# A change to a kernel

A Trainium2 kernel in Tile. Each change is traced through the code before it is run; then its result is given, and at the end why.

## The inputs

From the reference program:

~~~python
D_MODEL = 1024
BATCH = 1
SEQ = 1024
DEPTH = 1
D_FF = 2816
ROPE_THETA = 10000.0
NORM_EPS = 1e-6
Q_BLOCK = 128
H_A = 8
Q_LORA = 384
KV_LORA = 256
D_NOPE = 64
D_ROPE_A = 32
D_V_A = 64
H_IDX = 8
D_IDX = 32
TOPK_MAX = 256
DIL_PAIRS = ((128, 1), (512, 4), (2048, 16))
N_GROUPS_B = 3
H_B = 4
D_HEAD_B = 64
N_MOD = 9
COLS = (Q_LORA, KV_LORA, D_ROPE_A, D_IDX, H_IDX, 3 * N_GROUPS_B * H_B * D_HEAD_B, 2 * D_MODEL)
D_IN = sum(COLS)
WIDTH_A = H_A * D_V_A
WIDTH_B = H_B * D_HEAD_B
kernel_name = "hybrid_dsa_dilated_macaron_block"
_drawn_inputs = setup_inputs
def setup_inputs(seed: int = 0) -> dict:
    key = jax.random.key(seed)
    ks = jax.random.split(key, 32)
    L, D = DEPTH, D_MODEL
    def nrm(k, shape, fan_in):
        return jax.random.normal(k, shape, jnp.float32) * (fan_in ** -0.5)
    def gain(k, shape):
        return 1.0 + 0.05 * jax.random.normal(k, shape, jnp.float32)
    x = jax.random.normal(ks[0], (BATCH, SEQ, D), jnp.float32)
    c = jax.random.normal(ks[1], (BATCH, D), jnp.float32)
    positions = (jax.random.randint(ks[2], (BATCH, 1), 0, 512, dtype=jnp.int32)
                 + jnp.arange(SEQ, dtype=jnp.int32)[None, :])
    return {
        "x": x,
        "c": c,
        "positions": positions,
        "w_mod": 0.5 * nrm(ks[3], (L, D, N_MOD * D), D),
        "b_mod": 0.01 * jax.random.normal(ks[4], (L, N_MOD * D), jnp.float32),
        "g_pre_ffn1": gain(ks[5], (L, D)),
        "w_gate1": nrm(ks[6], (L, D, D_FF), D),
        "w_up1": nrm(ks[7], (L, D, D_FF), D),
        "w_down1": nrm(ks[8], (L, D_FF, D), D_FF),
        "g_post_ffn1": gain(ks[9], (L, D)),
        "g_pre_mix": gain(ks[10], (L, D)),
        "w_in": nrm(ks[11], (L, D, D_IN), D),
        "g_cq": gain(ks[12], (L, Q_LORA)),
        "g_ckv": gain(ks[13], (L, KV_LORA)),
        "w_uq": nrm(ks[14], (L, Q_LORA, H_A, D_NOPE + D_ROPE_A), Q_LORA),
        "w_uk": nrm(ks[15], (L, KV_LORA, H_A, D_NOPE), KV_LORA),
        "w_uv": nrm(ks[16], (L, KV_LORA, H_A, D_V_A), KV_LORA),
        "w_iq": nrm(ks[17], (L, Q_LORA, H_IDX, D_IDX), Q_LORA),
        "w_up_a": nrm(ks[18], (L, WIDTH_A, D), WIDTH_A),
        "w_up_b": nrm(ks[19], (L, WIDTH_B, D), WIDTH_B),
        "w_o": nrm(ks[20], (L, D, D), D),
        "g_post_mix": gain(ks[21], (L, D)),
        "g_pre_ffn2": gain(ks[22], (L, D)),
        "w_gate2": nrm(ks[23], (L, D, D_FF), D),
        "w_up2": nrm(ks[24], (L, D, D_FF), D),
        "w_down2": nrm(ks[25], (L, D_FF, D), D_FF),
        "g_post_ffn2": gain(ks[26], (L, D)),
    }
def setup_inputs(seed=0):
    import zlib
    import numpy as np
    out = dict(_drawn_inputs(seed))
    spreads = {}
    factors = {'b_mod': 3.125,
     'g_pre_ffn1': 4.202,
     'g_post_ffn1': 5.709,
     'g_pre_mix': 2.928,
     'g_cq': 4.743,
     'g_ckv': 4.034,
     'g_post_mix': 3.76,
     'g_pre_ffn2': 5.512,
     'g_post_ffn2': 7.714}
    for name, (base, spread) in spreads.items():
        noise = np.random.default_rng([zlib.crc32(name.encode()), seed]).standard_normal(out[name].shape)
        drawn = base * np.exp(spread * noise) if base else spread * noise
        out[name] = __import__('jax').numpy.asarray(drawn.astype(out[name].dtype))
    for name, factor in factors.items():
        out[name] = (out[name] * factor).astype(out[name].dtype)
    return out
~~~

## The kernel

This version passes the check below. Parts that the changes do not touch are left out, as marked.

~~~python
import math
from itertools import cycle
from contextlib import ExitStack
import numpy as np
import concourse.bass as bass
import concourse.tile as tile
from concourse import mybir
from concourse._compat import with_exitstack
F32 = mybir.dt.float32
F32R = mybir.dt.float32r
BF = mybir.dt.bfloat16
I32 = mybir.dt.int32
F16 = mybir.dt.float16
AF = mybir.ActivationFunctionType
ALU = mybir.AluOpType
PSUM = bass.MemoryType.PSUM
DRAM = bass.MemoryType.DRAM
D = 1024
S = 1024
DFF = 2816
P = 128
EPS = 1e-6
NB = DFF // 256
LOOK = 3
EARLY = 5
NPT, NAP = 6, 6
NEG = -1.0e30
THETA = 10000.0
def f(t):
    return t.bitcast(F32)
class Layer:
    def __init__(self, ctx, tc, aps):
# ... lines 33 to 35 left out
        ep = lambda name, bufs=1, **k: ctx.enter_context(tc.tile_pool(name=name, bufs=bufs, **k))
# ... lines 37 to 39 left out
        self.ident = self.const.tile([P, P], F32, name="ident")
# ... lines 41 to 43 left out
        self.ones = self.const.tile([P, P], F32R, name="ones")
        self.onef = self.const.tile([P, P], F32, name="onef")
        nc.gpsimd.memset(self.onef, 1.0)
        nc.vector.tensor_copy(self.ones, self.onef)
        self.identr = self.const.tile([P, P], F32R, name="identr")
        nc.vector.tensor_copy(self.identr, self.ident)
        self.mo = "tr"
        self.zero = self.const.tile([P, 1], F32, name="zero")
        nc.gpsimd.memset(self.zero, 0.0)
        self.rows = self.dram.tile([9, D], F32, name="rows")
        self.x1 = self.dram.tile([S, D], F32, name="x1")
    def raw(self, shape, name, dt=F32):
        return self.rawp.tile(shape, dt, name=name, tag="raw")
    def bank(self, name, tag="tr"):
        if tag in self.turns:
            tag = next(self.turns[tag])
        return self.ps.tile([P, 512], F32, name=name, tag=tag, bufs=2 if tag in ("pj", "tr") else 1)
    def split(self, hi, lo, src):
        self.nc.scalar.copy(hi, src)
        self.nc.vector.tensor_sub(lo, src, f(hi))
    def psplit(self, hi, lo, src):
        self.nc.scalar.copy(hi, src)
        self.nc.gpsimd.tensor_tensor(lo, src, f(hi), op=ALU.subtract)
    def rsqrt(self, out, ss, n, inv_n, role="a", E=None):
        E = E or self.nc.gpsimd
        v, y, t = (self.const.tile([P, n], F32, name=f"rs_{k}", tag=f"rs_{role}{k}", bufs=3) for k in "vyt")
        E.tensor_scalar(v, ss, -0.5 * inv_n, -0.5 * EPS, op0=ALU.mult, op1=ALU.add)
        E.tensor_scalar(y.bitcast(I32), v.bitcast(I32), -0.5, float(0x5F375A86 - 2 ** 22 - 2 ** 30),
                        op0=ALU.mult, op1=ALU.add)
        for it in range(3):
            r = y if it < 2 else out
            if n == 1:
                E.tensor_scalar(t, y, y, v, op0=ALU.mult, op1=ALU.mult)
                E.tensor_scalar(r, t, 1.5, y, op0=ALU.add, op1=ALU.mult)
            else:
                E.tensor_mul(t, y, y)
                E.tensor_mul(t, t, v)
                E.tensor_scalar(t, t, 1.5, None, op0=ALU.add)
                E.tensor_mul(r, y, t)
    def mm3(self, out, ah, al, bh, bl, start, stop):
        mm = self.nc.tensor.matmul
        mm(out, ah, bh, start=start, stop=False)
        mm(out, al, bh, start=False, stop=False)
        mm(out, ah, bl, start=False, stop=stop)
    def new_hT(self, name):
        r = []
        for h in range(2):
            r.append((self.big.tile([P, 8, 512], F32R, name=f"{name}h{h}", tag="big"),
                      self.big.tile([P, 8, 512], F32R, name=f"{name}l{h}", tag="big")))
        return r
    def emit_hT(self, hT, half, srcs, sh, tags=("tr",), ds=range(8)):
        nc = self.nc
        hi, lo = hT[half]
        for d in ds:
            b = self.bank(f"tr{d}", tag=tags[d % len(tags)])
            for j in range(4):
                nc.tensor.transpose(b[:, j * P:(j + 1) * P], srcs[j][:, d * P:(d + 1) * P], self.ident)
            nc.scalar.activation(hi[:, d, :], b, AF.Identity, bias=sh[:, d:d + 1])
            nc.vector.scalar_tensor_tensor(lo[:, d, :], b, sh[:, d:d + 1], f(hi[:, d, :]),
                                           op0=ALU.add, op1=ALU.subtract)
    def start_mod(self, tmp):
        nc, i = self.nc, self.i
        vr, self.vc = tmp[0:32, 0:P], tmp[:, P:P + 32]
        self.scol = self.const.tile([P, 8], F32, name="scol")
# ... lines 108 to 116 left out
    def mod_first(self, q, a, sh, acc, pool):
        nc, i = self.nc, self.i
        for k in range(8):
            r = pool.tile([P, 2, 256], F32, name=f"wm{k}", tag="wm")
# ... lines 121 to 131 left out
        t = self.const.tile([P, 4], F32, name="mct")
# ... lines 133 to 136 left out
        nc.vector.tensor_tensor(a[:, sl], a[:, sl], vc[:, 2, sl], op=ALU.add)
    def mod_rest(self, tile_, rows, vs):
        nc, i = self.nc, self.i
        gains = {4: "g_pre_mix", 7: "g_pre_ffn2", 2: "g_post_ffn1", 5: "g_post_mix", 8: "g_post_ffn2"}
        for v in vs:
            for h in range(2):
                c0 = v * D + h * 512
                acc = tile_("macc", F32)
                for k in range(8):
                    r = tile_("wr", F32)
                    nc.sync.dma_start(r, i["w_mod"][0, k * P:(k + 1) * P, c0:c0 + 512])
                    if k == 4:
                        bt, gt = rows[0][0:1, :], rows[1][0:1, :]
                        nc.sync.dma_start(bt, i["b_mod"][0:1, c0:c0 + 512])
                        if v in gains:
                            nc.sync.dma_start(gt, i[gains[v]][0:1, h * 512:(h + 1) * 512])
                    if k == 0:
                        nc.vector.tensor_scalar(acc, r, self.scol[:, 0:1], None, op0=ALU.mult)
                    else:
                        nc.vector.scalar_tensor_tensor(acc, r, self.scol[:, k:k + 1], acc, op0=ALU.mult, op1=ALU.add)
                    if k == 7:
                        ah, al = tile_("mah", F32R), tile_("mal", F32R)
                        self.split(ah, al, acc)
                    yield
                b = self.bank("mo", tag=self.mo)
                nc.tensor.matmul(b, self.ones, ah, start=True, stop=False)
                nc.tensor.matmul(b, self.ones, al, start=False, stop=True)
                if v in (4, 7):
                    nc.vector.scalar_tensor_tensor(bt, b[0:1, :], 1.0, bt, op0=ALU.add, op1=ALU.add)
                    nc.vector.tensor_mul(bt, bt, gt)
                else:
                    nc.vector.tensor_add(bt, b[0:1, :], bt)
                    if v in gains:
                        nc.vector.scalar_tensor_tensor(bt, bt, 1.0 if v == 5 else 0.5, gt, op0=ALU.mult, op1=ALU.mult)
                nc.sync.dma_start(self.rows[v:v + 1, h * 512:(h + 1) * 512], bt)
                yield
    def mod_cols(self, op, a, sh):
        nc, i = self.nc, self.i
        cols = self.const.tile([P, 5, 8], F32, name="cols")
        col = lambda x: x.rearrange("(k p) -> p k", p=P)
        for j, src in enumerate((i["b_mod"][0, 6 * D:7 * D], i["b_mod"][0, 7 * D:8 * D], i["g_pre_ffn2"][0])):
            nc.sync.dma_start(cols[:, j], col(src))
        for v in (7, 6):
            for h in range(2):
                c0 = v * D + h * 512
                t = op.tile([P, 2, 512], F32, name="macc", tag="p1", bufs=1)
                acc = t[:, 0]
                for kk in range(4):
                    r = op.tile([P, 2, 512], F32, name="wr", tag="p0", bufs=3)
                    nc.sync.dma_start(r, i["w_mod"][0, kk * 256:(kk + 1) * 256, c0:c0 + 512]
                                      .rearrange("(k p) f -> p k f", p=P))
                    for k in range(2):
                        o = r[:, k] if kk + k else acc
                        nc.scalar.activation(o, r[:, k], AF.Copy, scale=self.scol[:, 2 * kk + k:2 * kk + k + 1])
                        if kk + k:
                            nc.gpsimd.tensor_tensor(acc, acc, o, op=ALU.add)
                    yield
                m = op.tile([P, 2, 512], F32R, name="mah", tag="p0", bufs=3)
                self.psplit(m[:, 0], m[:, 1], acc)
                yield
                b = self.bank("mo", tag="gg")
                for l in range(2):
                    nc.tensor.matmul(b, self.ones, m[:, l], start=l == 0, stop=l == 1)
                nc.scalar.copy(t[0:1, 1], b[0:1, :])
                nc.sync.dma_start(self.rows[v:v + 1, h * 512:(h + 1) * 512], t[0:1, 1])
                yield
            nc.sync.dma_start(cols[:, 10 - v], col(self.rows[v]))
        nc.vector.tensor_tensor(sh, cols[:, 4], cols[:, 0], op=ALU.add)
        nc.vector.scalar_tensor_tensor(a, cols[:, 3], 1.0, cols[:, 1], op0=ALU.add, op1=ALU.add)
        nc.vector.tensor_tensor(a, a, cols[:, 2], op=ALU.mult)
    def turn(self, ys, d, sh, a=None):
        b = self.bank(f"tr{d}")
        for j in range(4):
            self.nc.tensor.transpose(b[:, j * P:(j + 1) * P], ys[:, j, d * P:(d + 1) * P], self.ident)
        t = ys[:, :, d * P:(d + 1) * P]
        b = b.rearrange("p (j q) -> p j q", j=4)
        if a is None:
            self.nc.vector.tensor_scalar(t, b, sh[:, d:d + 1], None, op0=ALU.add)
        elif d % 2:
            self.nc.vector.tensor_scalar(t, b, a[:, d:d + 1], sh[:, d:d + 1], op0=ALU.mult, op1=ALU.add)
        else:
            self.nc.scalar.activation(t, b, AF.Identity, bias=sh[:, d:d + 1], scale=a[:, d:d + 1])
        return t
    def vsplit(self, v, k, src, split):
        v = v[:, :, k].rearrange("p l (j q) -> p l j q", j=4)
        split(v[:, 0], v[:, 1], src)
    def first_half(self, V, y0, ds, sh, a=None):
        for d in ds:
            t = self.turn(y0, d, sh, a)
            self.vsplit(V[d // 4], d % 4, t, self.psplit if a is not None and d % 2 else self.split)
    def second_half(self, V, ys, sh, new, a=None):
        nc = self.nc
        c = lambda h, d: ys[h][:, :, d * P:(d + 1) * P]
# ... lines 230 to 248 left out
    def gate_up(self, W, raws, pools, V, wg, wu, ad):
# ... lines 250 to 252 left out
        def load(b, dh):
            for m, w in enumerate((wg, wu)):
                r = full[b, m, dh] = next(raws).tile([P, 4, 256], F32, name=f"rw{m}{dh}", tag="raw")
                nc.sync.dma_start(r, w[0, dh * 512:(dh + 1) * 512, b * 256:(b + 1) * 256]
                                  .rearrange("(k p) f -> p k f", p=P))
        def prep(b, i):
            if b in early and i < 2:
                for m, w in enumerate((wg, wu)):
                    r = self.raw([P, 4, P], f"re{m}{i}")
                    nc.sync.dma_start(r, w[0, i * 512:(i + 1) * 512, b * 256:b * 256 + P]
                                      .rearrange("(k p) f -> p k f", p=P))
                    cut(b, i, m, r)
                return
            for dh in range(2):
                if (b, 0, dh) not in full:
                    load(b, dh)
            for m in range(2):
                a11, a21, a12, a22 = (q(full[b, m, dh], j) for dh in range(2) for j in range(2))
                if i == 2:
                    if b == 0 and "s0" in pools:
                        s1 = pools["s0"][m].rearrange("p (k f) -> p k f", k=4)
                    else:
                        s1 = pools["s"].tile([P, 4, P], F32, name=f"s1{m}", tag=f"s1{m}", bufs=1)
                    tiles[b, 9, m] = s1
                    nc.gpsimd.tensor_tensor(s1, a21, a22, op=ALU.add)
                    nc.gpsimd.tensor_tensor(a21, a11, a21, op=ALU.subtract)
                    nc.gpsimd.tensor_tensor(a11, s1, a11, op=ALU.subtract)
                    nc.gpsimd.tensor_tensor(a12, a12, a11, op=ALU.subtract)
                cut(b, i, m, tiles[b, 9, m] if i == 5 else (a11, a12, a11, a21, a22, None, a12)[i])
            if i in (3, 6) and b + 1 < NB and b + 1 not in early:
                load(b + 1, i // 6)
        def cut(b, i, m, src):
            hi, lo = var[b, i, m] = [W.tile([P, 4, P], F32R, name=f"w{n}{m}", tag="w") for n in "hl"]
            (self.psplit if i == 5 or b in early and i == 0 else self.split)(hi, lo, src)
        def operands(b, i, x):
            out = lambda n, t: nc.sync.dma_start(ad[n, b], t)
            sub = lambda E, o, x, y: E.tensor_tensor(o, x, y, op=ALU.subtract)
            if i == 1:
                tiles[b, "21"] = x
                if b in early:
                    out(7, x[1])
                return
            if i != 1:
                tiles[b, {4: "22", 5: "12", 6: "11"}[i]] = x
                out({4: 1, 5: 2, 6: 0}[i], x[1])
            if i == 4:
                if b in early:
                    t = pools["p1"].tile([P, 2, 512], F32, name="p1", tag="p1", bufs=1)
                    nc.sync.dma_start(t[:, 1], ad[7, b])
                    tiles[b, "21"] = [t[:, 0], t[:, 1]]
                nc.gpsimd.tensor_tensor(x[0], tiles[b, "21"][1], x[1], op=ALU.add)
                out(3, x[0])
            if i == 6:
                (s1, _), (s3, a21), (s4, a12), (s2, a11) = (tiles[b, n] for n in ("22", "21", "12", "11"))
                sub(nc.gpsimd, s2, s1, a11)
                out(4, s2)
                sub(nc.vector, s3, a11, a21)
                out(5, s3)
                sub(nc.gpsimd, s4, a12, s2)
                out(6, s4)
        prepped = set()
        def opening(ks):
            for b in range(3):
# ... lines 316 to 323 left out
                if ks[-1] == 3:
                    t = pools["p0"].tile([P, 2, 512], F32, name="p0", tag="p0", bufs=3)
# ... lines 326 to 328 left out
        def steps(order, filler=None, ahead=()):
# ... lines 330 to 333 left out
            for s, (b, i) in enumerate(order):
# ... lines 335 to 338 left out
                for m in range(2):
# ... lines 340 to 344 left out
                    if m == 0 and i < 4:
                        if i == 0 and b in early and b > 2:
                            tiles[b, i] = [pools["x"].tile([P, 512], F32, name="px", tag="wr", bufs=4) for _ in range(2)]
                        else:
                            t = pools[f"p{i}"].tile([P, 2, 512], F32, name=f"p{i}", tag=f"p{i}", bufs=1 if i else 3)
# ... lines 350 to 364 left out
                if filler is not None and b > 2:
                    next(filler, None)
            for x in ahead:
                prep(*x)
                prepped.add(x)
        return steps
    def evac(self, junk, b, y, g, acc):
        self.nc.scalar.activation(junk, b, AF.Square, accum_out=acc)
        self.nc.vector.tensor_tensor(y, b, g, op=ALU.mult)
    def down(self, Ws, raws, wd, T, ad, y, G, junk, ss, post, nlate, filler=None):
# ... lines 375 to 379 left out
        C = lambda r, c, t: y[2 - r][:, t, dsl[c - 1]]
        sq = lambda r, c, t: ss[4 * (2 - r) + t][:, c - 1:c]
        add = lambda o, x, b, op=ALU.add: nc.vector.tensor_tensor(o, x, b, op=op)
        def normed(r, c, t, E):
            nc.scalar.activation(junk(), C(r, c, t), AF.Square, accum_out=sq(r, c, t))
            E.tensor_tensor(C(r, c, t), C(r, c, t), G[:, dsl[c - 1]], op=ALU.mult)
        def o1(b, t):
            nc.scalar.copy(C(1, 1, t), b)
        def o7(b, t):
            add(C(2, 1, t), C(1, 1, t), b)
        def o6(b, t):
            add(C(1, 2, t), C(1, 1, t), b)
            add(C(2, 1, t), C(2, 1, t), b)
        def o5(b, t):
            add(C(1, 2, t), C(1, 2, t), b)
            add(C(2, 2, t), C(2, 1, t), b)
            normed(2, 2, t, nc.vector)
        def o4(b, t):
            add(C(2, 1, t), C(2, 1, t), b, ALU.subtract)
            normed(2, 1, t, nc.vector)
        def o2(b, t):
            add(C(1, 1, t), C(1, 1, t), b)
            normed(1, 1, t, nc.vector)
        def o3(b, t):
            add(C(1, 2, t), C(1, 2, t), b)
            normed(1, 2, t, nc.vector)
# ... lines 406 to 408 left out
        bg = iter(())
        for n, (A, B, end) in enumerate(prods):
# ... lines 411 to 414 left out
            def mul(t, j, w, a):
                ts = slice(t * P, (t + 1) * P)
                self.mm3(bk[t], a[0][:, ts], a[1][:, ts], w[0], w[1], j == 0, j == NB - 1)
            def load(src, name, j, m):
                r = raws(n, j).tile([P, 2, 512], F32, name=name, tag="raw")
                nc.sync.dma_start(r[:, 0:m], src[:, j:j + m])
                return r
            for j in range(NB):
# ... lines 423 to 431 left out
                w, a = ([Ws(n, j).tile([P, 512], F32R, name=f"{m}{x}", tag="w") for x in "hl"] for m in "da")
# ... lines 433 to 452 left out
        for _ in post(1):
            pass
    def mixer_consts(self, pool):
        nc = self.nc
        tri = pool.tile([P, 256], BF, name="tri")
# ... lines 458 to 460 left out
        band = pool.tile([P, 384], BF, name="band")
# ... lines 462 to 467 left out
        res = pool.tile([P, 384], BF, name="res")
# ... lines 469 to 474 left out
    def rope_tables(self):
        nc = self.nc
        sh = [P, 16, 32]
# ... lines 478 to 489 left out
        nc.vector.tensor_tensor(r, pf.unsqueeze(2).to_broadcast(sh), inv.unsqueeze(1).to_broadcast(sh), op=ALU.mult)
# ... lines 491 to 507 left out
        self.csd = self.dram.tile([2, P, 8, 3, 32], F32, name="csd")
        for o in range(2):
            nc.scalar.activation(cs[o][:, :, 0, :], k[:, 8 * o:8 * o + 8], AF.Sin)
            nc.sync.dma_start(self.csd[o], cs[o])
    def rope(self, out1, out2, x1, x2, c, s, t, shape):
        nc = self.nc
        cb, sb = c.to_broadcast(shape), s.to_broadcast(shape)
        nc.vector.tensor_tensor(out1, x1, cb, op=ALU.mult)
        nc.vector.tensor_tensor(t[0], x2, sb, op=ALU.mult)
        nc.vector.tensor_tensor(out2, x2, cb, op=ALU.mult)
        nc.vector.tensor_tensor(t[1], x1, sb, op=ALU.mult)
        nc.vector.tensor_tensor(out1, out1, t[0], op=ALU.subtract)
        nc.vector.tensor_tensor(out2, out2, t[1], op=ALU.add)
    def load_w(self, W, src, n, name, rows=1024, per=None, split=None, rawp=None, hi=None):
# ... lines 522 to 525 left out
        for k0 in range(0, nk, per):
            m = min(per, nk - k0)
            r = (rawp or self.rawp).tile([P, m, n], F32, name=f"{name}r", tag="raw")
            nc.sync.dma_start(r, src[k0 * P:(k0 + m) * P, :].rearrange("(k p) f -> p k f", p=P))
            for j in range(m):
                hi = W.tile([P, n], F32R, name=f"{name}h", tag="w") if room is None else room[:, k0 + j]
                lo = W.tile([P, n], F32R, name=f"{name}l", tag="w")
# ... lines 533 to 536 left out
    def mixer_front(self, uT, second, W, cp, ce, mk, tb):
# ... lines 538 to 540 left out
        kiT = cp.tile([P, S], F32R, name="kiT")
        qn = [tb.tile([P, 8, P], F32, name=f"qn{j}") for j in range(2)]
        wi = cp.tile([P, 8, 8], F32, name="wi")
        rl2 = [tb.tile([P, 512], F32, name=f"rl{j}") for j in range(2)]
        cqh = [cp.tile([P, 3, 512], F32R, name=f"cqh{h}") for h in range(2)]
        cql = [cp.tile([P, 3, 512], F32R, name=f"cql{h}") for h in range(2)]
        self.ckvd = self.dram.tile([8, P, 4, P], F32, name="ckvd")
        gq = ce.tile([P, 384], F32, name="gq")
        nc.sync.dma_start(gq, i["g_cq"][0:1, :].broadcast_to([P, 384]))
        gk = ce.tile([P, 256], F32, name="gk")
        nc.sync.dma_start(gk, i["g_ckv"][0:1, :].broadcast_to([P, 256]))
        self.cs = tb.tile([P, 8, 2, 32], F32, name="cs")
        nc.sync.dma_start(self.cs, self.csd[0, :, :, 0:2, :])
        misc = ce.tile([P, 8, 72], F32, name="misc")
        ss = ce.tile([P, 16], F32, name="css")
        rs = ce.tile([P, 16], F32, name="crs")
        for part, (c0, n, nn, g) in enumerate(((0, 384, 384, gq), (384, 328, 256, gk))):
# ... lines 558 to 561 left out
            for t in range(8):
# ... lines 563 to 573 left out
                junk = ce.tile([P, 384], BF, name="cjunk", bufs=1)
# ... lines 575 to 619 left out
        self.krd = self.dram.tile([2, P, S], F32, name="krd")
# ... lines 621 to 631 left out
        for t in range(2, 8):
# ... lines 633 to 657 left out
            sct = idxp.tile([P, n], F32, name=f"isc{t}")
# ... lines 659 to 680 left out
        self.qd = self.dram.tile([2, 8, P, 8, P], F32, name="qd")
# ... lines 682 to 713 left out
    def topk(self, sc, pool, mask, off, bp):
        nc = self.nc
        A = [7, 4]
        order = [t for t in range(2, 8) if t not in A] + A
        nd = 6 - len(A)
        col = {t: j for j, t in enumerate(order)}
        dv, ac = slice(0, nd), slice(nd, 6)
        pb = pool.tile([P, 6], I32, name="pb")
        cand = pool.tile([P, 6], I32, name="cand")
        acc = pool.tile([P, 6], I32, name="acc")
        cnt = pool.tile([P, 6], F32, name="cnt")
        need = pool.tile([P, 6], F32, name="need")
        thr = pool.tile([P, 6], F32, name="thr")
        one = lambda x, t: x[:, col[t]:col[t] + 1]
        room = lambda t: mask[:, off[t]:off[t] + (t + 1) * P]
        def count(op, v, tiles):
            for t in tiles:
                nc.vector.tensor_scalar(mask[:, :(t + 1) * P], sc[t], 0.0 if v is None else one(f(v), t), 0.0,
                                        op0=op, op1=ALU.add, accum_out=one(cnt, t))
# ... lines 733 to 760 left out
        for t in range(2, 8):
            n = (t + 1) * P
            T = one(f(pb), t)
            e = room(t)
            s = self.rawp.tile([P, S], F16, name="scan", bufs=1)[:, :n]
# ... lines 766 to 770 left out
    def gates(self, uT, gp):
        nc, i = self.nc, self.i
        self.gd = self.dram.tile([16, P, S], F32, name="gd")
        gw = [gp.tile([P, 2, P], F32R, name=f"gw{j}") for j in range(8)]
        gr = [gp.tile([P, 2, P], F32, name=f"gr{j}") for j in range(4)]
        gt = [gp.tile([P, 512], F32, name=f"gt{j}") for j in range(2)]
# ... lines 777 to 790 left out
    def branch_b(self, uT, W, bp, last, gates, raws):
        nc, i = self.nc, self.i
        w_in = i["w_in"][0]
        self.bd = self.dram.tile([S, 3, 264], F32, name="bd")
        scale = 64 ** -0.5
        b2 = lambda name, dt=F32, bufs=3: bp.tile([P, 512], dt, name=name, tag=name, bufs=bufs)
        KH, KL = (bp.tile([P, 4, 3, P], F32R, name=n) for n in ("bKH", "bKL"))
        self.vd = self.dram.tile([2, 8, P, 512], F32, name="vd")
        st4 = lambda x, d, T: x[:, d, T // 2::4]
        for g in (0, None, 1, 2):
# ... lines 801 to 803 left out
            for k in range(8):
                src = w_in[k * P:(k + 1) * P, 712:3016].rearrange("p (j g e) -> p j g e", j=3, g=3)
                hi = W.tile([P, 512], F32R, name="wqh", tag="w")
                lo = W.tile([P, 512], F32R, name="wql", tag="w")
# ... lines 808 to 814 left out
                if g == 0:
                    v = W.tile([P, 2, 256], F32R, name="wv", tag="w")
# ... lines 817 to 825 left out
            if g is None:
                for T in range(8):
# ... lines 828 to 831 left out
                    V = self.rawp.tile([P, 2, 4, 2, 64], F32R, name="bW", bufs=2)
# ... lines 833 to 837 left out
            for T in range(8):
# ... lines 839 to 852 left out
                cs = bp.tile([P, 3, 32], F32, name="bcs", bufs=2)
# ... lines 854 to 861 left out
                V = bp.tile([P, 4, 2, 64], F32R, name="bV", bufs=3)
# ... lines 863 to 866 left out
                t12 = bp.tile([P, 512], F32, name="brt", bufs=1)
# ... lines 868 to 877 left out
                qn = bp.tile([P, 4, 2, 64], F32R, name="bqn", bufs=1)
                qs = qk[:, 0:256].rearrange("p (h e) -> p h e", h=4)
                self.psplit(qn[:, :, 0, :], qn[:, :, 1, :], qs)
                kh = bp.tile([P, 4, 2, 64], F32R, name="bkh", bufs=1)
                kl = bp.tile([P, 4, 2, 64], F32R, name="bkl", bufs=1)
                ks = qk[:, 256:512].rearrange("p (h e) -> p h e", h=4).unsqueeze(2).to_broadcast([P, 4, 2, 64])
                self.psplit(kh, kl, ks)
                qT = bp.tile([P, 4, P], F32R, name="bqT", bufs=1)
# ... lines 886 to 898 left out
                Pm = [bp.tile([P, 2, 256], F32, name="bP", tag="bP", bufs=2) for _ in range(2)]
                ob = bp.tile([P, 264], F32, name="ob", bufs=3)
# ... lines 901 to 918 left out
                for kb, _ in blocks:
# ... lines 920 to 923 left out
                    pts[kb] = [bp.tile([P, 512], F32R, name="bPT", tag="bPT", bufs=4) for _ in range(2)]
# ... lines 925 to 944 left out
    def combine_b(self, ap, oB, t):
        nc = self.nc
        r = ap.tile([P, 3, 264], F32, name="br", bufs=2)
        nc.sync.dma_start(r, self.bd[t * P:(t + 1) * P])
        m, l = r[:, :, 260:264], r[:, :, 256:260]
        M = ap.tile([P, 4], F32, name="cM", bufs=2)
        nc.vector.tensor_tensor(M, m[:, 0], m[:, 1], op=ALU.min)
        nc.vector.tensor_tensor(M, M, m[:, 2], op=ALU.min)
        e = ap.tile([P, 3, 4], F32, name="ce", bufs=2)
# ... lines 954 to 969 left out
    def branch_a(self, aw, ap, late, G, mask, off):
# ... lines 971 to 974 left out
        def weights(src, c0, n, tag):
            r = self.raw([P, 2, n], "akw")
            nc.sync.dma_start(r, src.rearrange("r h e -> r (h e)")[:, c0:c0 + n].rearrange("(k p) f -> p k f", p=P))
            w = aw.tile([P, 2, 2, n], F32R, name=tag, tag=tag, bufs=1)
            self.split(w[:, 0], w[:, 1], r)
            return w
        KK = self.big.tile([P, 2, 2, S], F32R, name="KK", tag="big")
        QQ = self.big.tile([P, 2, 2, 8, P], F32R, name="aq", tag="big")
        w0 = weights(i["w_uk"][0], 0, P, "wk")
        KE = [[KK[:, 0], KK[:, 1]], [ap.tile([P, 2, S], F32R, name=f"K{e}1") for e in "eo"]]
# ... lines 985 to 989 left out
        VV = {}
        oA = {}
        def keys(p):
            w = w0 if p == 0 else weights(i["w_uk"][0], p * P, P, "wk")
            K = KE[p % 2]
            for h in range(2):
                sl = slice(h * 512, (h + 1) * 512)
                b = self.bank("kpj", tag="gg")
                for k in range(2):
                    self.mm3(b, w[:, 0, k, :], w[:, 1, k, :], ckv[:, 4 * h:4 * h + 4, k, :],
                             ckv[:, 4 * h:4 * h + 4, 2 + k, :], k == 0, k == 1)
                for e in range(2):
                    rr = slice(64 * e, 64 * e + 64)
                    self.split(K[e][rr, 0, sl], K[e][rr, 1, sl], b[rr, :])
        def values(p2):
            w = weights(i["w_uv"][0], p2 * 256, 256, "wv")
            for x in range(2):
                VV[2 * p2 + x] = late.tile([P, 8, 2, P], F32R, name="aV", bufs=3)
# ... lines 1008 to 1020 left out
        def queries(p):
            for e in range(2):
                for l in range(2):
                    nc.sync.dma_start(f(QQ[:, e, l]), self.qd[l, 2 * p + e])
# ... lines 1025 to 1028 left out
        def begin(p):
            if p < 3:
                keys(p + 1)
            if p == 1:
                values(1)
            if p == 2:
                state["oB"] = G.rearrange("p (l k q) -> p l k q", l=2, k=2)
        def scores(p, e, g, t):
            K, Q, n = KE[p % 2][e], QQ[:, e], (t + 1) * P
            Pm = ap.tile([P, S], F32, name="aP", bufs=NAP)[:, :n]
            mx = late.tile([P, 2], F32, name="mx", bufs=4)
            if t == 2 * g:
                state["st"] = late.tile([P, 2], F32, name="st", bufs=4)
# ... lines 1042 to 1054 left out
        def mix(p, e, g, t):
            nj = 2 * g + 2
            if t == 2 * g:
                state["pt"] = [[late.tile([P, 4, 256], F32R, name="pt", tag="pt", bufs=NPT) for _ in range(2)]
                               for _ in range((nj + 3) // 4)]
                if e == 0 and g == 3:
                    state["of"] = [late.tile([P, 512], F32, name="of", bufs=2) for _ in range(2)]
                    if p % 2 == 0:
                        oA[p // 2] = self.big.tile([P, 2, 2, S], F32R, name="oA", tag="big")
# ... lines 1064 to 1085 left out
            tmp = late.tile([P, 256], F32, name="otmp", bufs=2)
# ... lines 1087 to 1104 left out
        oB = state["oB"]
        pre = self.big.tile([P, 4, 2, 512], F32R, name="wup", tag="big")
# ... lines 1107 to 1111 left out
    def mixer_out(self, W, zp, gab, oA, oB, wa0, filler):
        nc, i = self.nc, self.i
        z = [[zp.tile([P, 8, 512], F32R, name=f"z{h}{l}", tag="z", bufs=3) if h + l else
              self.big.tile([P, 8, 512], F32R, name="z00", tag="big") for l in range(2)] for h in range(2)]
        for cg in range(2):
            ah, al = self.load_w(W, i["w_up_a"][0][:, 512:1024], 512, "wua", rows=512) if cg else wa0
            bh, bl = self.load_w(W, i["w_up_b"][0][:, cg * 512:(cg + 1) * 512], 512, "wub", rows=256)
            for mm in range(4):
                m = 4 * cg + mm
                cl = slice(mm * P, (mm + 1) * P)
                ga, gb = gab[:, 2 * (m % 2), :], gab[:, 2 * (m % 2) + 1, :]
                nc.sync.dma_start(ga, self.gd[m])
                nc.sync.dma_start(gb, self.gd[8 + m])
                for h in range(2):
                    sl = slice(h * 512, (h + 1) * 512)
                    ba = self.bank("upa", tag="pj")
                    for k in range(4):
                        self.mm3(ba, ah[k][:, cl], al[k][:, cl], oA[k // 2][:, 0, k % 2, sl],
                                 oA[k // 2][:, 1, k % 2, sl], k == 0, k == 3)
                    bb = self.bank("upb", tag="pj")
                    for k in range(2):
                        self.mm3(bb, bh[k][:, cl], bl[k][:, cl], oB[:, 0, k, sl], oB[:, 1, k, sl], k == 0, k == 1)
                    nc.vector.scalar_tensor_tensor(ga[:, sl], ga[:, sl], 1.0, ba, op0=ALU.add, op1=ALU.mult)
                    nc.vector.scalar_tensor_tensor(gb[:, sl], gb[:, sl], 1.0, bb, op0=ALU.add, op1=ALU.mult)
                    nc.vector.tensor_add(ga[:, sl], ga[:, sl], gb[:, sl])
                    nc.scalar.activation(z[h][0][:, m, :], ga[:, sl], AF.Copy, scale=0.5)
                    nc.vector.scalar_tensor_tensor(z[h][1][:, m, :], ga[:, sl], 0.5, f(z[h][0][:, m, :]),
                                                   op0=ALU.mult, op1=ALU.subtract)
                    next(filler, None)
        return z
    def row(self, tile_, v):
        self.nc.sync.dma_start(tile_, self.rows[v:v + 1, :].broadcast_to([P, D]))
    def residual(self, y, xt, s1, r1, E):
        nc = self.nc
        E.tensor_tensor(s1[:, 0:1], s1[:, 0:1], s1[:, 1:2], op=ALU.add)
        self.rsqrt(r1, s1[:, 0:1], 1, 1.0 / D, "r", E)
        nc.vector.scalar_tensor_tensor(xt, y, r1, xt, op0=ALU.mult, op1=ALU.add)
    def prenorm(self, yt, xt, A, s1, r1, E):
        nc = self.nc
        nc.scalar.activation(yt, xt, AF.Square, accum_out=s1)
        self.rsqrt(r1, s1, 1, 1.0 / D, "p", E)
        if A is None:
            nc.vector.tensor_scalar(yt, xt, r1, None, op0=ALU.mult)
        else:
            nc.vector.scalar_tensor_tensor(yt, xt, r1, A, op0=ALU.mult, op1=ALU.mult)
@with_exitstack
def layer_kernel(ctx, tc, aps, out):
    nc = tc.nc
    L = Layer(ctx, tc, aps)
    x = aps["x"][0]
    tok = lambda t: slice(t * P, (t + 1) * P)
    pool = lambda name, bufs=1, **k: tc.tile_pool(name=name, bufs=bufs, reuse_waits="tile", **k)
    L.ps = ctx.enter_context(pool("ps", space=PSUM))
    gu_turns = lambda: {"pj": cycle(("pj", "s", "o", "pj", "pt", "gg"))}
    sums = lambda: [L.const.tile([P, 4], F32, name="sums", bufs=8) for t in range(8)]
    operands = lambda n: L.dram.tile([8, NB, P, 512], F32, name=f"act{n}")
    L.turns = gu_turns()
    right, ix = ExitStack(), ExitStack()
    y1 = right.enter_context(pool("fy", side="right")).tile([P, 4, D], F32, name="y1")
    bigv = lambda i: L.big.tile([P, 2, 4, 512], F32R, name=f"V{i}", tag="big")
    ad = operands(1)
    with pool("w1", 12) as W, pool("g1") as wk, pool("r1", 5) as L.rawp:
        jkf = [wk.tile([P, 512], F32, name=f"junk{j}") for j in range(2)]
        y = [L.big.tile([P, 4, D], F32, name="y0", tag="big"), y1]
        vc = wk.tile([P, 168], F32, name="vcs")
        L.start_mod(vc)
        sh = L.const.tile([P, 8], F32, name="sh1")
        a = vc[:, 160:168]
        V = [bigv(0), bigv(1)] + [None] * 5
        def norm(h, scale):
            s2 = L.const.tile([P, 4], F32, name=f"ss{h}")
            for t in range(4):
                nc.sync.dma_start(y[h][:, t, :], x[tok(4 * h + t), :])
                nc.scalar.activation(jks[t % 2], y[h][:, t, :], AF.Square, accum_out=s2[:, t:t + 1])
            rs = L.const.tile([P, 4], F32, name=f"rs{h}")
            L.rsqrt(rs, s2, 4, 1.0 / D)
            for t in range(4):
                scale(y[h][:, t, :], rs[:, t:t + 1])
        jks = [wk.tile([P, D], BF, name="jks", tag="macc")] * 2
# ... lines 1191 to 1194 left out
        GU = L.gate_up(W, cycle((L.rawp,)), pools, V, aps["w_gate1"], aps["w_up1"], ad)
# ... lines 1196 to 1208 left out
        with pool("vp") as vp:
            L.second_half(V, y, sh, lambda i: vp.tile([P, 2, 4, 512], F32R, name=f"V{i}") if i in (3, 5, 6)
# ... lines 1211 to 1215 left out
            mod = lambda vs: L.mod_rest(lambda name, dt: wk.tile([P, 512], dt, name=name, **(
                {} if name == "macc" else dict(tag="wr", bufs=4))), jkf, vs)
            fill = mod((2, 3, 4))
            GU([(b, i) for b in range(EARLY) for i in range(2, 7)] + [(b, i) for b in range(EARLY, NB) for i in range(7)], fill)
            L.turns = {}
        p1.close()
        with pool("dr", 4) as dr, pool("dw", 14) as dw, pool("f1") as fp:
            for _ in fill:
                pass
            right.close()
            y1 = right.enter_context(pool("fy2", side="right")).tile([P, 4, D], F32, name="y1")
            y = [L.big.tile([P, 4, D], F32, name="y0", tag="big"), y1]
            TT = [L.big.tile([P, 8, 512], F32, name="TT", tag="big") for _ in range(2)]
            A1 = fp.tile([P, D], F32, name="A1")
            A2 = fp.tile([P, D], F32, name="A2")
            L.row(A1, 2)
            L.row(A2, 4)
            sh2 = L.const.tile([P, 8], F32, name="sh2")
            nc.sync.dma_start(sh2, L.rows[3].rearrange("(k p) -> p k", p=P))
            ss = sums()
            uT = []
            jkb = fp.tile([P, 512], BF, name="jkb")
            def post1(h):
                for t in range(4 * h, 4 * h + 4):
                    yt = y[h][:, t % 4, :]
                    xt = fp.tile([P, D], F32, name="xt", bufs=3)
                    nc.sync.dma_start(xt, x[tok(t), :])
                    E = nc.vector if t in (4, 6) else nc.gpsimd
                    L.residual(yt, xt, ss[t], ss[t][:, 2:3], E)
                    yield
                    nc.sync.dma_start(L.x1[tok(t), :], xt)
                    L.prenorm(yt, xt, A2, ss[t][:, 2:3], ss[t][:, 3:4], E)
                    yield
                uT.append([L.big.tile([P, 8, 512], F32R, name=f"u{x}{h}", tag="big") for x in "hl"])
                if h == 0:
                    for _ in range(3):
                        yield
                    for d in range(8):
                        L.emit_hT(uT, 0, [y[0][:, j, :] for j in range(4)], sh2, ds=(d,))
                        yield
            Ws = lambda n, j: W if n == 0 or n < 6 and j % 2 == 0 else dw
            raws = lambda n, j: L.rawp if n == 0 or n < 6 and j // 2 % 2 == 0 else dr
            L.down(Ws, raws, aps["w_down1"], lambda j: TT[j // 8][:, j % 8], ad, y, A1, lambda: jkb, ss, post1, 2, mod((8, 5)))
    off, o = {}, 0
# ... lines 1260 to 1262 left out
    with pool("mk") as mk:
        mask = mk.tile([P, o], BF, name="mask")
        L.turns = {}
        with pool("wa", 16) as W, pool("r2", 4) as L.rawp, pool("cp") as cp, pool("ce") as ce, pool("tb") as tb:
            def second():
                L.emit_hT(uT, 1, [y1[:, j, :] for j in range(4)], sh2)
                right.close()
                ixp = ix.enter_context(pool("ix", side="right"))
                return right.enter_context(pool("gp", side="right")), ixp
            sc, gp, ixp = L.mixer_front(uT, second, W, cp, ce, mk, tb)
        with pool("wb", 24) as W, pool("bp") as bp, pool("r3", 2) as L.rawp:
            def raws():
                right.close()
                return right.enter_context(pool("r7", 3, side="right"))
# ... lines 1277 to 1281 left out
        G = gq.tile([P, 4096], F32R, name="gbuf")
        with pool("r4", 2, side="right") as L.rawp, pool("aw", side="right") as aw, pool("ap") as ap, pool("al") as late:
            oA, oB, wa0 = L.branch_a(aw, ap, late, G, mask, off)
    x2 = L.dram.tile([S, D], F32, name="x2")
    ad = operands(2)
    L.turns = {"pj": cycle(("pj", "s", "pj", "pt"))}
    with pool("w3", 13) as W, pool("r5", 3) as L.rawp, pool("o2") as op:
        sh = L.const.tile([P, 8], F32, name="sh3")
        a3 = L.const.tile([P, 8], F32, name="a3")
        fill = L.mod_cols(op, a3, sh)
        jk = op.tile([P, 512], BF, name="junk")
        with pool("zp") as zp:
            z = L.mixer_out(W, zp, zp.tile([P, 4, D], F32, name="gab", tag="gab"), oA, oB, wa0, fill)
            G = op.tile([P, D], F32, name="G2", tag="p2")
            L.row(G, 5)
            right.close()
            ys = [None, None]
            V = [None] * 7
            ss = sums()
            for h in range(2):
                ys[h] = L.big.tile([P, 4, D], F32, name=f"wy{h}", tag="big")
                xt = zp.tile([P, 4, D], F32, name=f"xt{h}", tag="gab")
                nc.sync.dma_start(xt, L.x1[4 * h * P:(4 * h + 4) * P, :].rearrange("(t p) d -> p t d", p=P))
                for c in range(2):
                    cl = slice(c * 512, (c + 1) * 512)
                    room = zp.tile([P, 8, 512], F32R, name="wohi", tag="z", bufs=3) if h and c else None
                    wh, wl = L.load_w(W, aps["w_o"][0][:, cl], 512, "wo", hi=room)
                    for j in range(4):
                        b = L.bank("wo", tag="pj")
                        for k in range(8):
                            L.mm3(b, z[h][0][:, k, tok(j)], z[h][1][:, k, tok(j)], wh[k], wl[k], k == 0, k == 7)
                        L.evac(jk, b, ys[h][:, j, cl], G[:, cl], ss[4 * h + j][:, c:c + 1])
                        next(fill, None)
                for j in range(4):
                    t = 4 * h + j
                    L.residual(ys[h][:, j, :], xt[:, j, :], ss[t], ss[t][:, 2:3], nc.vector)
                    nc.sync.dma_start(x2[tok(t), :], xt[:, j, :])
                    L.prenorm(ys[h][:, j, :], xt[:, j, :], None, ss[t][:, 2:3], ss[t][:, 3:4], nc.vector)
                if h == 0:
                    for _ in fill:
                        pass
                    V[0], V[1] = bigv(0), bigv(1)
                    L.first_half(V, ys[0], range(8), sh, a3)
        L.turns = gu_turns()
        r6x = ExitStack()
        r6 = r6x.enter_context(pool("r6", 2))
        with pool("vp2") as vp:
            r5 = L.rawp
            GU = L.gate_up(W, cycle((r5, r5, r5, r6, r6)), {"p0": op, "p1": op, "p2": op, "p3": vp, "s": vp}, V,
                           aps["w_gate2"], aps["w_up2"], ad)
            L.second_half(V, ys, sh, lambda i: bigv(i) if i == 4 else
                          vp.tile([P, 2, 4, 512], F32R, name=f"V{i}"), a3)
# ... lines 1334 to 1336 left out
        with r6x, pool("dr2", 6) as dr, pool("dw2", 24) as dw:
            y = [L.big.tile([P, 4, D], F32, name=f"y{h}", tag="big") for h in range(2)]
            TT = [L.big.tile([P, 8, 512], F32, name="TT", tag="big") for _ in range(2)]
            G3 = op.tile([P, D], F32, name="G3", tag="p1")
            L.row(G3, 8)
            ss = sums()
            def post2(h):
                for t in range(4 * h, 4 * h + 4):
                    xt = op.tile([P, D], F32, name="xt", tag="p0", bufs=3)
                    nc.sync.dma_start(xt, x2[tok(t), :])
                    if h == 0:
                        L.residual(y[0][:, t, :], xt, ss[t], ss[t][:, 2:3], nc.gpsimd)
                        nc.sync.dma_start(out[0, tok(t), :], xt)
                        yield
                        continue
                    s1, yt = ss[t], y[1][:, t % 4, :]
                    nc.vector.tensor_tensor(s1[:, 0:1], s1[:, 0:1], s1[:, 1:2], op=ALU.add)
                    L.rsqrt(s1[:, 2:3], s1[:, 0:1], 1, 1.0 / D, "r" if t < 7 else "p", nc.gpsimd if t < 7 else nc.vector)
                    for c in range(2):
                        sl = slice(512 * c, 512 * c + 512)
                        nc.vector.scalar_tensor_tensor(xt[:, sl], yt[:, sl], s1[:, 2:3], xt[:, sl],
                                                       op0=ALU.mult, op1=ALU.add)
                        (nc.sync if c else nc.scalar).dma_start(out[0, tok(t), sl], xt[:, sl])
                    yield
# ... lines 1361 to 1364 left out
_INS = ["x", "c", "positions", "w_mod", "b_mod", "g_pre_ffn1", "w_gate1", "w_up1", "w_down1", "g_post_ffn1",
        "g_pre_mix", "w_in", "g_cq", "g_ckv", "w_uq", "w_uk", "w_uv", "w_iq", "w_up_a", "w_up_b", "w_o",
        "g_post_mix", "g_pre_ffn2", "w_gate2", "w_up2", "w_down2", "g_post_ffn2"]
def kernel(**inputs):
# ... lines 1369 to 1372 left out
    arrays, aps = {}, {}
    for name in _INS:
        a = np.ascontiguousarray(inputs[name])
        arrays[f"in_{name}_dram"] = a
        aps[name] = nc.dram_tensor(f"in_{name}_dram", a.shape, mybir.dt.from_np(a.dtype), kind="ExternalInput").ap()
    out = nc.dram_tensor("out_0_dram", (1, S, D), F32, kind="ExternalOutput").ap()
# ... lines 1379 to 1383 left out
~~~

## The check

Each version is built for the chip and then run in the instruction-level simulator with its race detector on. The run must end, and the outputs must be finite and agree with the reference within bounds. A version can fail by a data race, a semaphore race, a deadlock, NaN or inf, wrong values, a read of memory that it has not written, or a refusal by the build. The simulator fills memory that was never written with NaN and refuses most reads of bytes that still belong to an earlier tile. Tile gives a tile its slot at its first write; tiles of one tag take their slots in the order in which the code first writes them, while other ready work may be reordered; a deadlock over slots is found when the kernel is built.

## Change 1, to the kernel above

~~~diff
--- before.py
+++ after.py
@@ -75,6 +75,10 @@
             if n == 1:
                 E.tensor_scalar(t, y, y, v, op0=ALU.mult, op1=ALU.mult)
                 E.tensor_scalar(r, t, 1.5, y, op0=ALU.add, op1=ALU.mult)
+            elif E is self.nc.vector:
+                E.tensor_mul(t, y, y)
+                E.tensor_mul(t, t, v)
+                E.scalar_tensor_tensor(r, t, 1.5, y, op0=ALU.add, op1=ALU.mult)
             else:
                 E.tensor_mul(t, y, y)
                 E.tensor_mul(t, t, v)
@@ -176,7 +180,7 @@
         col = lambda x: x.rearrange("(k p) -> p k", p=P)
         for j, src in enumerate((i["b_mod"][0, 6 * D:7 * D], i["b_mod"][0, 7 * D:8 * D], i["g_pre_ffn2"][0])):
             nc.sync.dma_start(cols[:, j], col(src))
-        for v in (7, 6):
+        for v in (7, 6, 8):
             for h in range(2):
                 c0 = v * D + h * 512
                 t = op.tile([P, 2, 512], F32, name="macc", tag="p1", bufs=1)
@@ -200,10 +204,12 @@
                 nc.scalar.copy(t[0:1, 1], b[0:1, :])
                 nc.sync.dma_start(self.rows[v:v + 1, h * 512:(h + 1) * 512], t[0:1, 1])
                 yield
-            nc.sync.dma_start(cols[:, 10 - v], col(self.rows[v]))
-        nc.vector.tensor_tensor(sh, cols[:, 4], cols[:, 0], op=ALU.add)
-        nc.vector.scalar_tensor_tensor(a, cols[:, 3], 1.0, cols[:, 1], op0=ALU.add, op1=ALU.add)
-        nc.vector.tensor_tensor(a, a, cols[:, 2], op=ALU.mult)
+            if v < 8:
+                nc.sync.dma_start(cols[:, 10 - v], col(self.rows[v]))
+            if v == 6:
+                nc.vector.tensor_tensor(sh, cols[:, 4], cols[:, 0], op=ALU.add)
+                nc.vector.scalar_tensor_tensor(a, cols[:, 3], 1.0, cols[:, 1], op0=ALU.add, op1=ALU.add)
+                nc.vector.tensor_tensor(a, a, cols[:, 2], op=ALU.mult)
     def turn(self, ys, d, sh, a=None):
         b = self.bank(f"tr{d}")
         for j in range(4):
@@ -362,7 +368,7 @@
                         else:
                             nc.gpsimd.tensor_tensor(x[1], x[1], x[0], op=ALU.mult)
                             operands(b, i, x)
-                if filler is not None and b > 2:
+                if filler is not None and b > 0:
                     next(filler, None)
             for x in ahead:
                 prep(*x)
@@ -1215,7 +1221,7 @@
             pools.update(p2=fs, p3=fs, s=fs)
             mod = lambda vs: L.mod_rest(lambda name, dt: wk.tile([P, 512], dt, name=name, **(
                 {} if name == "macc" else dict(tag="wr", bufs=4))), jkf, vs)
-            fill = mod((2, 3, 4))
+            fill = mod((2, 3, 4, 5))
             GU([(b, i) for b in range(EARLY) for i in range(2, 7)] + [(b, i) for b in range(EARLY, NB) for i in range(7)], fill)
             L.turns = {}
         p1.close()
@@ -1232,30 +1238,38 @@
             L.row(A2, 4)
             sh2 = L.const.tile([P, 8], F32, name="sh2")
             nc.sync.dma_start(sh2, L.rows[3].rearrange("(k p) -> p k", p=P))
-            ss = sums()
+            sq = [fp.tile([P, 4, 4], F32, name=f"sq{h}") for h in range(2)]
+            ss = [sq[t // 4][:, t % 4, :] for t in range(8)]
             uT = []
             jkb = fp.tile([P, 512], BF, name="jkb")
             def post1(h):
-                for t in range(4 * h, 4 * h + 4):
-                    yt = y[h][:, t % 4, :]
+                s0, s1, r0, r1 = (sq[h][:, :, q] for q in range(4))
+                nc.vector.tensor_tensor(s0, s0, s1, op=ALU.add)
+                L.rsqrt(r0, s0, 4, 1.0 / D, "a", nc.vector)
+                yield
+                for j in range(4):
+                    yt, t = y[h][:, j, :], tok(4 * h + j)
                     xt = fp.tile([P, D], F32, name="xt", bufs=3)
-                    nc.sync.dma_start(xt, x[tok(t), :])
-                    E = nc.vector if t in (4, 6) else nc.gpsimd
-                    L.residual(yt, xt, ss[t], ss[t][:, 2:3], E)
+                    nc.sync.dma_start(xt, x[t, :])
+                    nc.vector.scalar_tensor_tensor(yt, yt, sq[h][:, j, 2:3], xt, op0=ALU.mult, op1=ALU.add)
+                    nc.sync.dma_start(L.x1[t, :], yt)
+                    nc.scalar.activation(xt, yt, AF.Square, accum_out=sq[h][:, j, 1:2])
                     yield
-                    nc.sync.dma_start(L.x1[tok(t), :], xt)
-                    L.prenorm(yt, xt, A2, ss[t][:, 2:3], ss[t][:, 3:4], E)
+                L.rsqrt(r1, s1, 4, 1.0 / D, "a", nc.vector)
+                for j in range(4):
+                    yt = y[h][:, j, :]
+                    nc.vector.scalar_tensor_tensor(yt, yt, sq[h][:, j, 3:4], A2, op0=ALU.mult, op1=ALU.mult)
                     yield
                 uT.append([L.big.tile([P, 8, 512], F32R, name=f"u{x}{h}", tag="big") for x in "hl"])
                 if h == 0:
-                    for _ in range(3):
+                    for _ in range(2):
                         yield
                     for d in range(8):
                         L.emit_hT(uT, 0, [y[0][:, j, :] for j in range(4)], sh2, ds=(d,))
                         yield
             Ws = lambda n, j: W if n == 0 or n < 6 and j % 2 == 0 else dw
             raws = lambda n, j: L.rawp if n == 0 or n < 6 and j // 2 % 2 == 0 else dr
-            L.down(Ws, raws, aps["w_down1"], lambda j: TT[j // 8][:, j % 8], ad, y, A1, lambda: jkb, ss, post1, 2, mod((8, 5)))
+            L.down(Ws, raws, aps["w_down1"], lambda j: TT[j // 8][:, j % 8], ad, y, A1, lambda: jkb, ss, post1, 2)
     off, o = {}, 0
     for t in range(2, 8):
         off[t] = o
@@ -1291,9 +1305,9 @@
         fill = L.mod_cols(op, a3, sh)
         jk = op.tile([P, 512], BF, name="junk")
         with pool("zp") as zp:
-            z = L.mixer_out(W, zp, zp.tile([P, 4, D], F32, name="gab", tag="gab"), oA, oB, wa0, fill)
             G = op.tile([P, D], F32, name="G2", tag="p2")
             L.row(G, 5)
+            z = L.mixer_out(W, zp, zp.tile([P, 4, D], F32, name="gab", tag="gab"), oA, oB, wa0, fill)
             right.close()
             ys = [None, None]
             V = [None] * 7
@@ -1317,9 +1331,10 @@
                     L.residual(ys[h][:, j, :], xt[:, j, :], ss[t], ss[t][:, 2:3], nc.vector)
                     nc.sync.dma_start(x2[tok(t), :], xt[:, j, :])
                     L.prenorm(ys[h][:, j, :], xt[:, j, :], None, ss[t][:, 2:3], ss[t][:, 3:4], nc.vector)
-                if h == 0:
+                if h:
                     for _ in fill:
                         pass
+                else:
                     V[0], V[1] = bigv(0), bigv(1)
                     L.first_half(V, ys[0], range(8), sh, a3)
         L.turns = gu_turns()
@@ -1339,6 +1354,11 @@
             TT = [L.big.tile([P, 8, 512], F32, name="TT", tag="big") for _ in range(2)]
             G3 = op.tile([P, D], F32, name="G3", tag="p1")
             L.row(G3, 8)
+            bg = [op.tile([P, D], F32, name="bg", tag="p0", bufs=3) for _ in range(2)]
+            nc.sync.dma_start(bg[0], aps["b_mod"][0:1, 8 * D:9 * D].broadcast_to([P, D]))
+            nc.sync.dma_start(bg[1], aps["g_post_ffn2"][0:1, :].broadcast_to([P, D]))
+            nc.vector.tensor_tensor(G3, G3, bg[0], op=ALU.add)
+            nc.vector.scalar_tensor_tensor(G3, G3, 0.5, bg[1], op0=ALU.mult, op1=ALU.mult)
             ss = sums()
             def post2(h):
                 for t in range(4 * h, 4 * h + 4):
~~~

### Trace

**Step 1. Hunks in order.**
- `rsqrt`: a new Vector branch for n > 1, three operations on the [P, n] const tiles `v`, `y`, `t`.
- `mod_cols`: the loop goes over (7, 6, 8). The column read-back is skipped for 8, and `sh` and `a` are now written inside the generator after v == 6. Touches op tags `p0` and `p1`, bank `gg`, `rows[8]`.
- `steps`: the filler is pulled from b > 0 instead of b > 2. Touches wk tag `wr`, `macc` and bank `tr`.
- First `fill`: `mod((2, 3, 4, 5))`. `down` loses its filler `mod((8, 5))`.
- `post1`: statistics go into `sq[h]` [P, 4, 4]; the root is taken for four tiles at once on Vector; `yt` holds the residual and `xt` becomes the square's junk.
- Mixer tail: `G2` (tag `p2`) and its row 5 load move above `mixer_out`.
- wo loop: the drain of `fill` moves from h == 0 to h == 1; `first_half` stays at h == 0.
- Second down: `G3` gets bias and gain through two `bg` tiles (tag `p0`).

**Step 2. `rsqrt` on Vector.** `E.scalar_tensor_tensor(r, t, 1.5, y, op0=ALU.add, op1=ALU.mult)` computes (t + 1.5)·y, with t = y²·v and v = −0.5(mean + eps). That equals the else branch's last two lines. For it = 0 and 1, r is y, same element in and out; for it = 2, r is `out`. All operands are SBUF, fp32, and start at partition 0. Correct.

**Step 3. First filler and rows.** `mod_rest` yields 8 times in k plus once per half, so 9·2·4 = 72 yields for four vectors. Pulls in the main `GU` from b > 0 number 4·5 + 6·7 = 62, and the rest goes in `for _ in fill: pass`. Rows 2, 3, 4 and 5 are therefore written before `L.row(A1, 2)`, `L.row(A2, 4)`, the `sh2` load, and later `L.row(G, 5)`. v = 5 takes the branch `1.0 if v == 5`, as before. Row 8 has moved to `mod_cols`.

Could the earlier pull wedge the `wr` slots? Tiles `px` share that tag, with 4 slots, and if they live until b = 3 or 4, a filler load traced at b = 1 must wait for them. The printed `GU` steps do not consume the filler's results, so other ready work may pass the waiting load. The lines that read `px` and set `pools["x"]` are left out, so nothing further is claimed.

**Step 4. `post1`.** `ss[t] = sq[t // 4][:, t % 4, :]`, so `sq(r, c, t)` in `down` accumulates into columns 0 and 1 of slot t. The new code adds the two into s0, puts the root into column 2, and takes `sq[h][:, j, 2:3]` as the scalar. After the s0 add, column 1 is free, and `accum_out=sq[h][:, j, 1:2]` refills it for j = 0..3. The second `rsqrt` reads s1 [P, 4] after all four and writes column 3. Each is a plain tile dependency.

`yt` = y·r + x is stored to `L.x1`, squared, then scaled by r1 and `A2`; the old code gave the same value. Yields at h = 0: 1 + 4 + 4 + 2 + 8 = 19; the old count is 8 + 3 + 8 = 19. `emit_hT` comes after the four scalings in code order. No fault.

**Step 5. `G2` moved.** Row 5 is complete from step 3, and `p2` in `op` holds no other printed tile between the old place and the new one. `mod_cols` uses `p0` and `p1` only. The move is harmless.

**Step 6. Does `mod_cols` reach the write of `sh` and `a` before `first_half` reads them?** Yields per (v, h): one at the end of each `kk` trip, four; one after `self.psplit(m[:, 0], m[:, 1], acc)`; one after the `self.rows` store. That is 6, so 12 per v, and 24 for v = 7 and v = 6. The block

`if v == 6: nc.vector.tensor_tensor(sh, ...)`

stands after the h loop. It runs only when the generator is resumed from its 24th yield, so on the 25th `next`.

Pulls before `first_half`:
- `mixer_out` has `next(filler, None)` in the h loop: cg 2 · mm 4 · h 2 = 16.
- The wo loop at h = 0 has `next(fill, None)` per j: c 2 · j 4 = 8.

Total 24. The first pull runs to yield 1, so the 24th stops at yield 24: v = 6, h = 1, just after the row store. The load of `cols[:, 4]`, the two Vector lines for `a` and the one for `sh` have not been traced.

Is there another pull? Between `fill = L.mod_cols(op, a3, sh)` and `first_half` every line is printed, and the callees given `fill` are `mixer_out` only. `load_w` has unseen lines but takes no filler. `evac`, `residual` and `prenorm` are printed whole and pull nothing. The old code closed the gap with `for _ in fill: pass` at h == 0; the diff changes that guard to `if h:` and leaves `first_half` in the `else`.

**Step 7. What `first_half` reads.** `L.first_half(V, ys[0], range(8), sh, a3)` calls `turn` with a given. d = 0: `activation(t, b, AF.Identity, bias=sh[:, 0:1], scale=a[:, 0:1])`. d = 1: `tensor_scalar(t, b, a[:, 1:2], sh[:, 1:2], ...)`. d = 7 likewise. Tiles `sh3` and `a3` are const tiles under their own names, created just above, and their only writers are the three lines in `mod_cols`.

Tile tracks dependencies in traced order, so these reads have no earlier writer. The writes come on the 25th pull, in the h = 1 wo loop, and are ordered as writes after the reads. At the reads, the tiles have had no first write and so have no slot. This is certain on every schedule: reads of memory never written.

**Step 8. Remaining places.** For v = 8, the pulls at h = 1 number 8 and the drain after h = 1 completes `rows[8]` before `L.row(G3, 8)`. Row 8 carries no bias, and `G3` becomes (row + b_mod)·0.5·g_post_ffn2, the same expression `mod_rest` had. The two `bg` tiles take two of three `p0` slots and are released after the `G3` lines, so `post2`'s `xt` can follow. Operands are SBUF fp32 with Vector forms already covered in step 2. Nothing further.

**Step 9. Weighing.** The wait for the `wr` slots in step 3 is only possible, and rests on unseen lines. Step 6 is an exact shortfall of one pull: 24 taken, 25 needed. It should fail as a read of unwritten memory, either when the tile is refused or when the simulator meets the bytes; NaN downstream would only be the consequence. The forecast is a failure of that kind.

Verdict before the run: it reads memory that it has not written, or goes out of bounds (chance of passing: 4 in 100).

### Result

The version read memory that it had not written, or went out of bounds.

~~~text
RuntimeError: Attempt to read data for sbuf tensor a3_15811 (id: 2077) accessed memory that's uninitialized
~~~

## Trying a fix

Step 6 found this fault and step 7 its readers: the refused tensor `a3_15811` is the `a3` that `turn` reads after 24 pulls of `fill`. A repair can supply the 25th pull before `first_half`; at that call, it leaves the v = 8 work behind the h = 1 loop.

~~~diff
--- before.py
+++ after.py
@@ -1336,4 +1336,5 @@
                         pass
                 else:
+                    next(fill, None)
                     V[0], V[1] = bigv(0), bigv(1)
                     L.first_half(V, ys[0], range(8), sh, a3)
~~~

The added pull resumes after yield 24, traces the load of `cols[:, 4]` and the writes of `sh` and `a3`, then stops at the first yield of v = 8. `first_half` therefore has both writers before it. That pull also opens one `p1` and one `p0` tile earlier, and the h = 1 pulls finish the `p1` tile. Since the simulator was already running, the build accepted the earlier slots. The remaining risk is a fault hidden in the second half, such as around `G3`. Chance of passing: 90 in 100.

The patched version passed the check.

The run confirms the 25th pull as a cure, on the simulator only: the patched version was not run on a chip. No part of the change is given up. "leaves the v = 8 work behind the h = 1 loop" is false: pull 25 starts it, pulls 26 to 33 in that loop continue it, and the drain finishes it. "the build accepted the earlier slots" was unproven for the extra pull's tiles until this run.

## Why change 1 failed

Tile orders a read only after writes traced before it, and a generator's code after a yield is traced only on the next resume. The passing kernel was protected by `for _ in fill: pass` at h == 0, which the change moved to h == 1. On a chip the scale and shift would be whatever bytes lay there, hence wrong values (not run).

The trace in hindsight. Step 6 decided it, and its count is exact; step 7 follows it to the reads. Step 9 left open where the refusal would come: the message names an SBUF tensor in a simulator read, so the build did not refuse it. That does not contradict step 7, which speaks of the point at which the reads are traced; the first write is traced later. The other counts hold: 62 pulls against 72 yields, 19 against 19, and 8 pulls at h = 1. The doubt in step 3 about `wr` slots rested on left-out lines. The patched version keeps the earlier filler pull and passed, so it builds and ends there. The code checked in steps 4, 5 and 8 also stands in the patched version.

To carry over. When a change moves the drain of a generator past a consumer of its results, count the pulls made before that consumer against the yields that stand before the writes it needs: code after the n-th yield runs only on pull n + 1.
